# A change to a kernel

A Trainium2 kernel in raw Bass. Each change is traced through the code before it is run; then its result is given, and at the end why.

## The inputs

From the reference program:

~~~python
D_MODEL = 1024
BATCH = 1
SEQ = 512
DEPTH = 1
GRID_W = 64
CTX_LEN = 256
D_MIX = D_MODEL
C_CONV = D_MIX // 2
CONV_K = 31
N_HEADS = 8
QK_NOPE = 64
QK_ROPE = 32
V_DIM = 64
Q_LORA = 384
KV_LORA = 256
D_FF = 2816
FFN_K = 3
Q_BLOCK = 128
ROPE_THETA = 10000.0
LN_EPS = 1e-5
ALPHA = (2 * DEPTH) ** 0.25
BETA = (8 * DEPTH) ** -0.25
D_IN = 2 * C_CONV + Q_LORA + KV_LORA + QK_ROPE
SOFTMAX_SCALE = (QK_NOPE + QK_ROPE) ** -0.5
F32 = jnp.float32
RMS_EPS = 1e-6
N_ATTN_HEADS = 8
ATTN_HEAD_DIM = 64
ATTN_W = N_ATTN_HEADS * ATTN_HEAD_DIM
IDX_HEADS = 16
IDX_DIM = 32
IDX_Q = IDX_HEADS * IDX_DIM
TOPK_MAX = 256
Q_BLOCK_2 = 64
N_BUCKETS = 32
MAX_DISTANCE = 128
RWKV_HEADS = 8
RWKV_HEAD = 64
RWKV_W = RWKV_HEADS * RWKV_HEAD
DECAY_LORA = 64
ICLR_LORA = 64
GATE_LORA = 128
RWKV_IN = 3 * RWKV_W + DECAY_LORA + ICLR_LORA + GATE_LORA
GN_EPS = 64e-5
RWKV_START = 3 * ATTN_W + IDX_Q + IDX_DIM + IDX_HEADS
N_IN = RWKV_START + RWKV_IN + 2 * D_MODEL
N_EXPERTS = 64
N_GROUPS = 8
def setup_inputs(seed=0):
    out = dict(first_inputs(seed))
    for name, value in second_inputs(seed + 1).items():
        if name != "x":
            out[name + "_2"] = value
    return out
def setup_inputs(seed=0):
    import zlib
    import numpy as np
    out = dict(_drawn_inputs(seed))
    spreads = {}
    factors = {'conv_dw_b': 3.715,
     'conv_ln_b': 4.115,
     'q_norm_g': 5.28,
     'kv_norm_g': 3.186,
     'norm1_g_2': 3.768,
     'k_k_2': 64.0,
     'k_a_2': 5.123,
     'lnx_g_2': 36.528,
     'lnx_b_2': 44.16,
     'final_g_2': 7.494,
     'conv_ln_g': 2.814,
     'rel_bias_2': 5.876,
     'decay_up_2': 4.434,
     'norm2_g_2': 8.0,
     'router_bias_2': 7.524}
    for name, (base, spread) in spreads.items():
        noise = np.random.default_rng([zlib.crc32(name.encode()), seed]).standard_normal(out[name].shape)
        drawn = base * np.exp(spread * noise) if base else spread * noise
        out[name] = jnp.asarray(drawn.astype(out[name].dtype))
    for name, factor in factors.items():
        out[name] = (out[name] * factor).astype(out[name].dtype)
    return out
~~~

## The kernel

This version passes the check below. Parts that the changes do not touch are left out, as marked.

~~~python
from contextlib import ExitStack
import numpy as np
import concourse.bass as bass
from concourse import mybir
F32 = mybir.dt.float32
I32 = mybir.dt.int32
U32 = mybir.dt.uint32
ALU = mybir.AluOpType
ACT = mybir.ActivationFunctionType
AX = mybir.AxisListType
P = 128
D = 1024
KD = D // P
T = 512
# ... lines 15 to 35 left out
    at = 0
# ... lines 37 to 40 left out
NCOLS = _lay([
# ... lines 42 to 44 left out
    ("norm1_g_2", KD), ("tshift_mu_2", 14), ("decay_w0_2", 4), ("iclr_a0_2", 4),
    ("k_k_2", 4), ("k_a_2", 4), ("r_k_2", 4), ("lnx_g_2", 4), ("lnx_b_2", 4), ("ada_b_2", 2 * KD),
# ... lines 47 to 50 left out
        self.sem, self.n = ctx.enter_context(nc.semaphore(name)), 0
    def by(self, instruction, step=1):
        instruction.then_inc(self.sem, step)
        self.n += step
        return self.n
def link(engine, instruction, signal):
    engine.wait_ge(signal.sem, signal.by(instruction))
class Program:
    pass
class Memory:
    def __init__(self, tensor, size):
        self.tensor, self.free, self.place = tensor, [(0, size)], {}
    def buffer(self, name, shape):
        n = -(-int(np.prod(shape[1:])) // 8) * 8
        for i, (at, size) in enumerate(self.free):
# ... lines 66 to 77 left out
    def release(self, *names):
        for name in names:
            at, n, _ = self.place[name]
            self.free.append((at, n))
        merged = []
        for at, n in sorted(x for x in self.free if x[1]):
            if merged and merged[-1][0] + merged[-1][1] == at:
                merged[-1] = (merged[-1][0], merged[-1][1] + n)
            else:
                merged.append((at, n))
        self.free = merged
def setup(nc, ctx, dram):
    K = Program()
    K.dram = dram
    arena = ctx.enter_context(nc.sbuf_tensor("arena", [P, ARENA], F32))
    K.memory = Memory(arena, ARENA)
    K.dma_signal = lambda name: Signal(nc, ctx, name)
    sb = K.buffer = K.memory.buffer
    K.flag = lambda name: Signal(nc, ctx, name)
    K.ident = sb("ident", [P, P])
    K.ones = sb("ones", [P, P])
    K.cols = sb("cols", [P, NCOLS])
    K.ws = sb("ws", [P, 2, WS_COLS])
    K.mod = sb("mod", [P, MOD, 2])
    K.fold = sb("fold", [P, 8, KD])
    K.res = sb("res", [P, NT, D])
    K.row = sb("row", [P, 4, D])
    K.stats = sb("stats", [P, 6, 2, 6])
    K.mv = sb("mv", [P, 6, 2])
    K.rstd = sb("rstd", [P, 6])
    K.psum = ctx.enter_context(nc.psum_tensor("psum", [P, 8 * 512], F32))
    K.bank = [K.psum[:, 512 * i:512 * i + 512] for i in range(8)]
    K.ws_landed = [K.flag(f"ws_landed{i}") for i in range(2)]
    K.ws_issued = 0
    K.ws_freed = []
    K.ws_taken = 0
    K.act_step = K.flag("act_step")
    K.dve_step = K.flag("dve_step")
    K.pool_step = K.flag("pool_step")
    K.rows_landed = K.flag("rows_landed")
# ... lines 118 to 131 left out
    K.own = []
    K.ws_freed = [None] * len(K.ws_freed)
# ... lines 134 to 136 left out
    K.flag = signal
def col(K, name, i=0, n=1):
    return K.cols[:, COLS[name] + i:COLS[name] + i + n]
# ... lines 140 to 166 left out
def free(K, signal, value=None):
# ... lines 168 to 185 left out
def phase_modulate(nc, K, ctx):
    d, sb = K.dram, K.buffer
    K.h1 = K.buffer("h1", [P, KD, KEYS])
    K.stage = sb("ada_w_stage", [P, 4, WS_COLS])
    K.part = sb("ada_part", [P, 2, 512])
    cx = sb("cx", [P, NCT, D])
    K.vec, K.vec2, K.sel = sb("ada_vec", [P, KD, 32]), sb("ada_vec2", [P, KD, 32]), sb("ada_sel", [P, 2])
    K.sel_rows = sb("ada_sel_rows", [P, P])
    small = K.flag("small_landed")
    xin = [K.flag(f"x_landed{j}") for j in range(NT + NCT)]
    K.ada_in = [K.flag(f"ada_landed{i}") for i in range(4)]
# ... lines 197 to 206 left out
    with nc.Block() as block:
# ... lines 208 to 236 left out
        def _(sp):
            small.by(sp.dma_start(K.cols[:, :], d["cols"]), 16)
            small.by(sp.dma_start(K.ident[:, :], d["ident"]), 16)
# ... lines 240 to 248 left out
        def _(act):
            act.wait_ge(small.sem, 32)
            act.wait_ge(zeroed.sem, 2)
            act.activation(K.vec[:, :, 0], col(K, "c", 0, KD), ACT.Silu)
            act.activation(K.vec[:, :, 1], col(K, "c_ctx", 0, KD), ACT.Silu)
            silu.by(act.activation(K.vec2[:, :, 0], col(K, "c_2", 0, KD), ACT.Silu))
            act.wait_ge(var.sem, 1)
            root.by(act.activation(K.rstd[:, :], K.rstd[:, :], ACT.Sqrt))
# ... lines 257 to 262 left out
            for n in range(0, 2 * KD, 2):
                act.wait_ge(turned.sem, n + 1)
                moved[0].by(act.activation(K.h1[:, n // 2, 0:CTX], ring(n)[:, 0:CTX], ACT.Identity,
                                           bias=K.mod[:, SH1 + n // 2, 1:2], scale=K.mod[:, SC1 + n // 2, 1:2]))
# ... lines 267 to 272 left out
        def _(dve):
            dve.wait_ge(small.sem, 32)
# ... lines 275 to 277 left out
            for j, x in enumerate(tiles):
# ... lines 279 to 282 left out
            link(dve, dve.reciprocal(K.rstd[:, :], K.rstd[:, :]), K.dve_step)
            for j, x in enumerate(tiles):
                normed.by(dve.tensor_scalar(x, x, K.mv[:, j, 0:1], K.rstd[:, j:j + 1], ALU.subtract, ALU.mult))
            dve.wait_ge(summed.sem, 4)
            for v in range(2):
                link(dve, dve.tensor_tensor(K.mod[:, 0:2 * KD, v], sum_bank[:, :, v], col(K, "b_ada", 0, 2 * KD), ALU.add), K.dve_step)
# ... lines 289 to 292 left out
    K.memory.release("cx")
def phase_project(nc, K, ctx):
    d = K.dram
    sb = K.buffer
    K.vpad = sb("vpad", [P, 4, T + 2 * PAD])
    K.cq = sb("cq", [P, KQ, T])
    K.ckv = sb("ckv", [P, KKV, KEYS])
    K.kr = sb("kr", [P, KEYS])
    K.rope = sb("rope", [P, 2, T])
    sg, krs = sb("sg", [P, 4, T]), sb("krs", [P, T])
# ... lines 303 to 315 left out
    with nc.Block() as block:
        @block.tensor
        def _(pe):
# ... lines 319 to 342 left out
            for n, (tile, c, lo, size, _) in enumerate(latents):
# ... lines 344 to 378 left out
        def _(act):
# ... lines 380 to 386 left out
            for b in range(4):
                act.wait_ge(gate_mm.sem, b + 1)
                gate_sb.by(act.activation(sg[:, b, :], K.bank[b][:, :], ACT.Sigmoid))
# ... lines 390 to 395 left out
            for n, (_, _, _, size, out) in enumerate(latents):
# ... lines 397 to 408 left out
        def _(dve):
            for b in range(4):
                dve.wait_ge(gate_sb.sem, b + 1)
                dve.wait_ge(a_mm.sem, b + 1)
                a_sb.by(dve.tensor_tensor(K.vpad[:, b, PAD:PAD + T], K.bank[b][:, :], sg[:, b, :], ALU.mult))
            dve.wait_ge(summed.sem, ADA_TILES)
            link(dve, dve.tensor_tensor(K.mod[:, 2 * KD:MOD, 0], sum_bank[:, 2 * KD:MOD, 0], col(K, "b_ada", 2 * KD, MOD - 2 * KD), ALU.add), K.dve_step)
            link(dve, dve.tensor_scalar(K.fold[:, 0, :], K.mod[:, SC2:SC2 + KD, 0], 1.0, None, ALU.add), K.dve_step)
            link(dve, dve.tensor_tensor(K.fold[:, 1, :], K.fold[:, 0, :], col(K, "ln1_b", 0, KD), ALU.mult), K.dve_step)
            link(dve, dve.tensor_tensor(K.fold[:, 1, :], K.fold[:, 1, :], K.mod[:, SH2:SH2 + KD, 0], ALU.add), K.dve_step)
            link(dve, dve.tensor_tensor(K.fold[:, 0, :], K.fold[:, 0, :], col(K, "ln1_g", 0, KD), ALU.mult), K.dve_step)
# ... lines 420 to 426 left out
    K.memory.release("h1", "sg", "krs", "ada_w_stage", "gt")
def phase_mix(nc, K, ctx):
    d = K.dram
    sb = K.buffer
    K.cat = sb("cat", [P, KD, T])
# ... lines 432 to 451 left out
    mean_mm, cent, sq_c, var_mm, var, root_c, nrm = (sig(n) for n in (
# ... lines 453 to 469 left out
    with nc.Block() as block:
        @block.tensor
        def _(pe):
# ... lines 473 to 476 left out
            for i, (bank, lo, size) in enumerate(((1, 0, CTX), (2, CTX, T))):
# ... lines 478 to 484 left out
            for n, (inner, operands, size, _, _) in enumerate(jobs):
# ... lines 486 to 551 left out
        def _(act):
            sq_q.by(act.activation(sq[:, 0:KQ, :], K.cq[:, :, :], ACT.Square))
            sq_kv.by(act.activation(sq[:, 3, 0:512].rearrange("p (k n) -> p k n", k=2), K.ckv[:, :, 0:CTX], ACT.Square))
            act.wait_ge(ss.sem, 1)
            sq_kv.by(act.activation(sq[:, 0:KKV, :], K.ckv[:, :, CTX:KEYS], ACT.Square))
            for i, (_, lo, size) in enumerate(sum_banks):
                act.wait_ge(ms.sem, i + 1)
                buf = sq[:, 2, :] if i == 0 else rs[:, lo:lo + size]
                root.by(act.activation(buf, buf, ACT.Sqrt))
            for n, (_, _, size, dst, scale) in enumerate(jobs):
                act.wait_ge(mm.sem, n + 1)
                out.by(act.activation(dst, K.bank[3 + n % 5][:, 0:size], ACT.Copy, scale=scale))
            def exps(n):
# ... lines 565 to 567 left out
                ex.by(act.activation(prob[:, n % 2, :], S[n % 2], ACT.Exp, bias=nmax[:, n:n + 1], accum_out=rsum[:, n:n + 1]))
# ... lines 569 to 578 left out
            for k in range(4):
                act.wait_ge(cent.sem, k + 1)
                sq_c.by(act.activation(sq[:, k, :], conv[:, k, :], ACT.Square))
# ... lines 582 to 585 left out
            root_c.by(act.activation(rs[:, 0:T], rs[:, 0:T], ACT.Sqrt))
            for k in range(4):
                act.wait_ge(nrm.sem, k + 1)
                act.activation(K.cat[:, k, :], conv[:, k, :], ACT.Silu, bias=col(K, "conv_ln_b", k), scale=col(K, "conv_ln_g", k))
# ... lines 590 to 614 left out
        def _(dve):
            for i, (bank, lo, size) in enumerate(sum_banks):
# ... lines 617 to 620 left out
            for i, (bank, lo, size) in enumerate(sum_banks):
                dve.wait_ge(root.sem, i + 1)
                buf = sq[:, 2, :] if i == 0 else rs[:, lo:lo + size]
                link(dve, dve.reciprocal(buf, buf), K.dve_step)
                for k in range(KKV if i else KQ):
                    x = K.ckv[:, k, lo:lo + size] if i else K.cq[:, k, :]
                    g = col(K, "kv_norm_g" if i else "q_norm_g", k)
# ... lines 628 to 634 left out
            def taps(n):
                for k in range(4):
                    x, w = K.vpad[:, k, n:n + T], col(K, "conv_dw_w", CONV_K * k + n)
                    if n == 0:
                        tap.by(dve.tensor_scalar(conv[:, k, :], x, w, col(K, "conv_dw_b", k), ALU.mult, ALU.add))
# ... lines 640 to 645 left out
            def output(qt):
                dve.wait_ge(pv.sem, HEADS * (qt + 1))
                u = slice(HEADS * qt, HEADS * qt + HEADS)
                link(dve, dve.reciprocal(rsum[:, u], rsum[:, u]), K.dve_step)
# ... lines 650 to 662 left out
            for k in range(4):
                cent.by(dve.tensor_tensor(conv[:, k, :], conv[:, k, :], rs[:, 0:T], ALU.subtract))
# ... lines 665 to 668 left out
            link(dve, dve.reciprocal(rs[:, 0:T], rs[:, 0:T]), K.dve_step)
            for k in range(4):
                nrm.by(dve.tensor_tensor(conv[:, k, :], conv[:, k, :], rs[:, 0:T], ALU.mult))
    K.memory.release("sq", "rs", "qn", "qr", "qs", "kn", "v", "prob", "probT", "nmax", "rsum", "att", "vpad", "cq", "ckv", "kr", "rope")
def project_tokens(K, pe, lhs, tiles, per, mm, before=None):
# ... lines 674 to 690 left out
def phase_output(nc, K, ctx):
    d, sb, sig = K.dram, K.buffer, K.flag
    K.h = sb("h", [P, KD, T])
# ... lines 694 to 696 left out
    with nc.Block() as block:
# ... lines 698 to 706 left out
        def _(dve):
            for t in range(NT):
# ... lines 709 to 714 left out
                link(dve, dve.reciprocal(K.rstd[:, t:t + 1], K.rstd[:, t:t + 1]), K.dve_step)
                normed.by(dve.tensor_scalar(K.res[:, t, :], K.res[:, t, :], K.mv[:, t, 0:1], K.rstd[:, t:t + 1], ALU.subtract, ALU.mult))
        @block.scalar
        def _(act):
            for t in range(NT):
                act.wait_ge(var.sem, t + 1)
                root.by(act.activation(K.rstd[:, t:t + 1], K.rstd[:, t:t + 1], ACT.Sqrt))
            for k in range(KD):
                act.wait_ge(turned.sem, k + 1)
                moved.by(act.activation(K.h[:, k, :], K.bank[k % 4], ACT.Identity, bias=K.fold[:, 1, k:k + 1], scale=K.fold[:, 0, k:k + 1]))
    K.memory.release("gated", "cat")
def phase_ffn_up(nc, K, ctx):
    d, sb, sig = K.dram, K.buffer, K.flag
    K.hmid = sb("hmid", [P, NF, T])
    aw = sb("ada2_stage", [P, 2, WS_COLS])
    K.arow = sb("arow", [P, 4, D])
# ... lines 731 to 739 left out
    with nc.Block() as block:
# ... lines 741 to 776 left out
        def _(act):
# ... lines 778 to 781 left out
            for n in range(NF):
                if n >= 3:
                    act.wait_ge(done.sem, n - 2)
                for half in range(2):
                    act.wait_ge(summed.sem, 2 * n + half + 1)
                    seed.by(act.activation(conv[:, n % 3, half, :], K.bank[2 * (n % 3) + half], ACT.Identity, bias=taps[:, n, 4 * half + 3:4 * half + 4],
                                           scale=taps[:, n, 4 * half + 1:4 * half + 2]))
# ... lines 789 to 800 left out
        def _(dve):
# ... lines 802 to 804 left out
            for n in range(NF):
# ... lines 806 to 812 left out
                if j == 4:
                    dve.wait_ge(a2cols.sem, 4)
                    link(dve, dve.tensor_tensor(K.fold[:, 3, :], col_bank[:, 0:KD, 0], col(K, "ada_b_2", 0, KD), ALU.add), K.dve_step)
                    link(dve, dve.tensor_tensor(K.fold[:, 2, :], col_bank[:, KD:2 * KD, 0], col(K, "ada_b_2", KD, KD), ALU.add), K.dve_step)
                    link(dve, dve.tensor_scalar(K.fold[:, 2, :], K.fold[:, 2, :], 1.0, None, ALU.add), K.dve_step)
                    link(dve, dve.tensor_tensor(K.fold[:, 2, :], K.fold[:, 2, :], col(K, "norm1_g_2", 0, KD), ALU.mult), a2out)
# ... lines 819 to 855 left out
    K.memory.release("ffn_taps", "ffn_conv", "ada2_stage", "ada_part", "ada_vec", "ada_vec2", "ada_sel", "ada_sel_rows")
def phase_ffn_down(nc, K, ctx):
    d, sb, sig = K.dram, K.buffer, K.flag
# ... lines 859 to 865 left out
    with nc.Block() as block:
# ... lines 867 to 892 left out
        def _(dve):
            for t in range(NT):
# ... lines 895 to 901 left out
                link(dve, dve.reciprocal(K.rstd[:, t:t + 1], K.rstd[:, t:t + 1]), K.dve_step)
                dve.wait_ge(K.rows_landed.sem, K.rows_landed.n)
                link(dve, dve.scalar_tensor_tensor(out=x, in0=x, scalar=K.mv[:, t, 0:1], in1=K.row[:, 1, :], op0=ALU.subtract, op1=ALU.mult), K.dve_step)
                link(dve, dve.scalar_tensor_tensor(out=x, in0=x, scalar=K.rstd[:, t:t + 1], in1=K.row[:, 2, :], op0=ALU.mult, op1=ALU.add), normed)
            for t in range(NT):
# ... lines 907 to 909 left out
                link(dve, dve.reciprocal(K.rstd[:, t:t + 1], K.rstd[:, t:t + 1]), K.dve_step)
                scaled.by(dve.tensor_scalar(z[:, t, :], K.res[:, t, :], K.rstd[:, t:t + 1], None, ALU.mult))
        @block.scalar
        def _(act):
            for t in range(NT):
                act.wait_ge(var.sem, t + 1)
                root.by(act.activation(K.rstd[:, t:t + 1], K.rstd[:, t:t + 1], ACT.Sqrt))
            for t in range(NT):
                act.wait_ge(normed.sem, t + 1)
                squared.by(act.activation(z[:, t, :], K.res[:, t, :], ACT.Square, accum_out=K.rstd[:, t:t + 1]))
            for t in range(NT):
                act.wait_ge(ms.sem, t + 1)
                root2.by(act.activation(K.rstd[:, t:t + 1], K.rstd[:, t:t + 1], ACT.Sqrt))
            for k in range(KD):
                act.wait_ge(turned.sem, k + 1)
                moved.by(act.activation(K.h[:, k, :], K.bank[k % 4], ACT.Identity, bias=K.fold[:, 3, k:k + 1], scale=K.fold[:, 2, k:k + 1]))
    K.rows_expected = K.rows_landed.n
    K.memory.release("gated2", "z", "hmid")
ZQ, ZK, ZIQ, ZIK, ZR, ZKK, ZV, ZWA, ZG, ZIW = 0, 4, 8, 12, 13, 17, 21, 25, 26, 27
NZ = 28
TOE = 640
def phase_in2(nc, K, ctx):
    d, sb, sig = K.dram, K.buffer, K.flag
    K.z = sb("z2", [P, NZ, T])
    K.v2 = sb("v2", [P, NT, T])
    K.toe = sb("toe", [P, HEADS, T])
# ... lines 936 to 939 left out
    K.toe_dma = toe_dma
# ... lines 941 to 1024 left out
    K.memory.release("relb", "hot", "toe_line")
# ... lines 1026 to 1028 left out
def phase_sparse(nc, K, ctx):
    d, sb, sig = K.dram, K.buffer, K.flag
    K.att2 = sb("att2", [P, 4, T])
# ... lines 1032 to 1051 left out
    with nc.Block() as block:
# ... lines 1053 to 1108 left out
        def _(act):
            act.wait_ge(iw_mm.sem, 1)
            iw_out.by(act.activation(iw[:, :, :].rearrange("p t h -> p (t h)"), K.bank[7], ACT.Copy, scale=(IDX_HEADS * IDX_DIM) ** -0.5))
# ... lines 1112 to 1120 left out
            def exps(n):
# ... lines 1122 to 1125 left out
                for h in range(2):
                    ex.by(act.activation(prob[:, n % 2, h, 0:w], logit[:, n % 2, h, 0:w], ACT.Exp, bias=nmax[:, 2 * n + h:2 * n + h + 1],
# ... lines 1128 to 1136 left out
                o_sb.by(act.activation(K.att2[:, :, P * qt:P * qt + P], K.bank[6 + qt % 2].rearrange("p (c q) -> p c q", c=4), ACT.Copy))
            for n in range(UNITS + 2):
                if n < UNITS:
                    exps(n)
                if n >= 2:
                    turned(n - 2)
                if n >= PAIRS + 2 and (n - 2) % PAIRS == 1:
                    output((n - 2) // PAIRS - 1)
            output(NT - 1)
        @block.gpsimd
        def _(pool):
            K.toe_dma.by(pool.dma_start(d["toe_wide"][0:P * HEADS * TOE].rearrange("(p n) -> p n", p=P),
                                      d["toe_line"].rearrange("h t -> (h t)").partition_broadcast(P)), 16)
            for qt in range(1, NT):
                pool.wait_ge(ix_add.sem, IDX_HEADS * qt)
                b = score[:, P * qt:P * qt + P]
                diag.by(pool.affine_select(out=b, in_=b, compare_op=ALU.is_ge, fill=NEG, base=0, pattern=[[-1, P]], channel_multiplier=1))
                if qt == 1:
                    pool.wait_ge(K.toe_dma.sem, 32)
                    src = d["toe_wide"][P - 1:P - 1 + P * (HEADS * TOE - 1)].rearrange("(p n) -> p n", p=P)
                    for h in range(HEADS):
                        K.toe_dma.by(pool.dma_start(K.toe[:, h, :], src[:, TOE * h:TOE * h + T]), 16)
        @block.vector
        def _(dve):
            dve.wait_ge(iw_out.sem, 1)
            for qt in range(1, NT):
                w = keys(qt)
                for h in range(IDX_HEADS):
                    m = GROUPS_IX * (qt - 1) + h // 4
                    x = dots[:, m % 2, h % 4, 0:w]
                    dve.wait_ge(ix_act.sem, m + 1)
                    if h == 0:
                        ix_add.by(dve.tensor_scalar(score[:, 0:w], x, iw[:, qt, 0:1], None, ALU.mult))
                    else:
                        dve.wait_ge(ix_add.sem, ix_add.n)
                        ix_add.by(dve.scalar_tensor_tensor(out=score[:, 0:w], in0=x, scalar=iw[:, qt, h:h + 1],
                                                           in1=score[:, 0:w], op0=ALU.mult, op1=ALU.add))
                dve.wait_ge(diag.sem, qt)
                for r in range(TOPK // 8):
                    src = (left if r else score)[:, 0:w]
                    link(dve, dve.max(top[:, :], src), K.dve_step)
                    link(dve, dve.match_replace(left[:, 0:w], top[:, :], src, TAKEN), K.dve_step)
                m = masked[qt - 1]
                link(dve, dve.tensor_tensor(m[:, :], left[:, 0:w], score[:, 0:w], ALU.is_equal), K.dve_step)
                link(dve, dve.tensor_scalar(m[:, :], m[:, :], -1.0e30, None, ALU.mult), cut)
            dve.wait_ge(K.toe_dma.sem, 16 * (2 + HEADS))
            def logits(n):
                qt, p = divmod(n, PAIRS)
                w = keys(qt)
                x = logit[:, n % 2, :, 0:w]
                dve.wait_ge(s_mm.sem, n + 1)
                if n >= 2:
                    dve.wait_ge(ex.sem, 2 * (n - 1))
                link(dve, dve.scalar_tensor_tensor(out=x, in0=banks2(2 * (n % 2), w), scalar=ATT_SCALE, in1=K.toe[:, 2 * p:2 * p + 2, T - w:T],
                                                   op0=ALU.mult, op1=ALU.add), lg)
                if qt:
                    link(dve, dve.tensor_tensor(x, x, masked[qt - 1][:, :].unsqueeze(1).to_broadcast([P, 2, w]), ALU.add), K.dve_step)
                mx.by(dve.tensor_reduce(nmax[:, 2 * n:2 * n + 2], x, AX.X, ALU.max, negate=True))
            def norm(n):
                w = keys(n // PAIRS)
                dve.wait_ge(ex.sem, 2 * n + 2)
                link(dve, dve.reciprocal(rsum[:, 2 * n:2 * n + 2], rsum[:, 2 * n:2 * n + 2]), K.dve_step)
                x = prob[:, n % 2, :, 0:w]
                pn.by(dve.tensor_tensor(x, x, rsum[:, 2 * n:2 * n + 2].unsqueeze(2).to_broadcast([P, 2, w]), ALU.mult))
            for n in range(UNITS + 1):
                if n < UNITS:
                    logits(n)
                if n:
                    norm(n - 1)
    K.memory.release("iw", "masked1", "masked2", "masked3", "top", "nmax2", "rsum2", "v2", "toe")
C = P
NCH = T // C
SUB = 16
DECAY = float(np.exp(-0.5))
M_D, M_F, M_DT, M_S, M_I, M_BLOCK = range(6)
def phase_recur(nc, K, ctx):
    d, sb, sig = K.dram, K.buffer, K.flag
    row = K.row[:, :, :].rearrange("p a n -> p (a n)")
    ar = sb("ar", [P, 4, 2, T])
    bk = sb("bk", [P, 4, 2, T])
# ... lines 1217 to 1224 stand in the diff
    s = sig
    masks_in, shifted, inv_mu = s("masks_landed"), s("shifted"), s("inv_mu")
# ... lines 1227 to 1233 stand in the diff
        def _(sp):
            masks_in.by(sp.dma_start(masks[:, :, :], d["masks"]), 16)
            masks_in.by(sp.dma_start(ups[:, :, :], d["ups"]), 16)
            for n in [LANE * lane + t for lane in range(UNROLL) for t in range(8, LANE, NT)]:
                filled.by(sp.dma_start(d["expert_out"][n:n + NT].rearrange("b p n -> p b n"), K.res[:, :, :]), 16)
            sp.wait_ge(filled.sem, filled.n)
# ... lines 1240 to 1246 stand in the diff
                    pe.wait_ge(lo_w.sem, c)
# ... lines 1248 to 1285 stand in the diff
        @block.vector
# ... lines 1287 to 1293 stand in the diff
                dve.tensor_scalar(x[:, 0:1], x[:, 0:1], small[:, n:n + 1], None, ALU.mult).then_inc(K.dve_step.sem, 1)
# ... lines 1295 to 1327 stand in the diff
    tt = row[:, 2048:3072].rearrange("p (h t) -> p h t", h=HEADS)
    inv["Q"] = row[:, 2048:3072].rearrange("p (g n) -> p g n", g=2)
    gb = row[:, 3072:4096].rearrange("p (h t) -> p h t", h=HEADS)
    mh = K.ws[:, 0, 0:2048].rearrange("p (h m t) -> p h m t", h=HEADS, m=2)
    bkz = K.ws[:, 0, 2048:4096].rearrange("p (h m t) -> p h m t", h=HEADS, m=2)
    xu = K.ws[:, 1, 0:1024].rearrange("p (a t) -> p a t", a=2)
    state = K.ws[:, 1, 1024:1536].rearrange("p (q n) -> p q n", q=4)
    tm = K.z[:, ZWA:ZWA + 3, :]
    y = K.y = lambda c: zv[:, :, C * c:C * c + C]
    steps = [
        ("D'", "D", "D2", False), ("D", "D'", "D2'", False), ("D2'", "D2", "D4", False), ("D2", "D2'", "D4'", False), ("D4", "D4'", "D8'", False),
        ("D2'", "Q", "Q", True), ("D4'", "Q", "Q", True), ("D8'", "Q", "Q", True), ("Q", None, "D4'", False),
        ("D4'", "F", "D", False), ("F", "D4'", "D'", False), ("D'", "D", "D2", False), ("D", "D'", "D2'", False), ("D2", "D2'", "D4", False),
        ("D'", "Q", "Q", True), ("D2'", "Q", "Q", True), ("D4", "Q", "Q", True)]
    zero, bz_in = s("state_zeroed"), s("bkz_ready")
    pr_mm, pr_out, tr_pe, tr_out = s("products"), s("products_masked"), s("tm_turned"), s("tm_out")
    st_mm, st_act, st_dve = s("inverse_step"), s("inverse_copied"), s("inverse_added")
    x_mm, x_out, u_mm, u_out, y_mm, y_out, s_mm, s_out = (s(n) for n in ("x_mm", "x_out", "u_mm", "u_out", "y_mm", "y_out", "state_mm", "state_out"))
    adds = [i for i, x in enumerate(steps) if x[3]]
    copies = [i for i, x in enumerate(steps) if not x[3]]
    def after_step(engine, c, i, g):
        if steps[i][3]:
            engine.wait_ge(st_dve.sem, 2 * (len(adds) * c + adds.index(i)) + g + 1)
        else:
            engine.wait_ge(st_act.sem, 2 * (len(copies) * c + copies.index(i)) + g + 1)
    def maker(name, i):
        return max((j for j in range(i) if steps[j][2] == name), default=None)
    pair = lambda banks: K.psum[:, 512 * banks:512 * banks + 1024].rearrange("p (q h n) -> p q h n", q=4, h=2)
    halves = lambda ap: ap.rearrange("p (q h n) -> p q h n", q=4, h=2)
    with nc.Block() as block:
        @block.tensor
        def _(pe):
            for c in range(NCH):
                now = slice(C * c, C * c + C)
                if c:
                    pe.wait_ge(s_out.sem, c)
                    pe.wait_ge(y_out.sem, 2 * c)
                for j in range(3):
                    for q in range(4):
                        src = zv[:, q, now] if j == 2 else bk[:, q, j, now]
                        last = pe.transpose(K.bank[j][:, P * q:P * q + P], src, K.ident[:, :])
                    tr_pe.by(last)
                pe.wait_ge(bz_in.sem, c + 1)
                for j in range(2):
                    for q in range(4):
                        bank = K.bank[(3 + 4 * j + q) % 8]
                        if 4 * j + q >= 5:
                            pe.wait_ge(tr_out.sem, 3 * c + 4 * j + q - 4)
                        for h in range(2):
                            last = pe.matmul(bank[:, 256 * h:256 * h + 256], bkz[:, 2 * q + h, j, :], ar[:, q, :, now], start=True, stop=True)
                        pr_mm.by(last)
                for g in range(2):
                    pe.wait_ge(pr_out.sem, 10 * c + 2 * g + 2)
                    for h in range(4):
                        q = 2 * g + h // 2
                        last = pe.matmul(K.bank[3 + 2 * g][:, C * h:C * h + C], ar[:, q, 0, now], bkz[:, 4 * g + h, 0, :], start=True, stop=True)
                    pr_mm.by(last)
                pe.wait_ge(pr_out.sem, 10 * c + 10)
                for i, (left, right, _, _) in enumerate(steps):
                    for g in range(2):
                        if i >= 4:
                            after_step(pe, c, i - 4, g)
                        for name in (left, right):
                            if name is not None and maker(name, i) is not None:
                                after_step(pe, c, maker(name, i), g)
                        for h in range(4):
                            out, a = K.bank[(2 * i + g) % 8][:, C * h:C * h + C], inv[left][:, g, C * h:C * h + C]
                            if right is None:
                                last = pe.transpose(out, a, K.ident[:, :])
                            else:
                                last = pe.matmul(out, a, inv[right][:, g, C * h:C * h + C], start=True, stop=True)
                        st_mm.by(last)
                for g in range(2):
                    for i in range(len(steps) - 4, len(steps)):
                        after_step(pe, c, i, g)
                pe.wait_ge(zero.sem, 2)
                for h in range(HEADS):
                    q = h // 2
                    out = K.psum[:, P * h:P * h + P]
                    pe.matmul(out, mh[:, h, 0, :], tm[:, 2, P * q:P * q + P], start=True, stop=False)
                    last = pe.matmul(out, ar[:, q, 0, now], state[:, q, :], start=False, stop=True)
                x_mm.by(last)
                for h in range(HEADS):
# ... lines 1411 to 1413 left out
                    pe.matmul(out, ar[:, q, 1, now], state[:, q, :], start=False, stop=True)
# ... lines 1415 to 1431 left out
        def _(act):
            for c in range(NCH):
# ... lines 1434 to 1436 left out
                for n, i in enumerate(copies):
# ... lines 1438 to 1441 left out
        def _(pool):
            link(pool, pool.memset(bkz[:, :, :, :], 0.0), zero)
            link(pool, pool.memset(state[:, :, :], 0.0), zero)
            for c in range(NCH):
                if c:
                    pool.wait_ge(pr_mm.sem, 10 * c)
                for h in range(HEADS):
                    a = 64 * (h % 2)
                    link(pool, pool.tensor_copy(bkz[a:a + 64, h, :, :], bk[a:a + 64, h // 2, :, C * c:C * c + C]), K.pool_step if h < HEADS - 1 else bz_in)
        @block.vector
        def _(dve):
            spread_mask = lambda m, n: masks[:, m, :].unsqueeze(1).to_broadcast([P, n, P])
            for c in range(NCH):
                for n in range(8):
# ... lines 1456 to 1464 left out
                    else:
                        m = masks[:, M_S:M_S + 2, :].unsqueeze(1).to_broadcast([P, 2, 2, P])
# ... lines 1467 to 1484 left out
                for what, (mm, at, to, out) in enumerate(((x_mm, 0, xu[:, 0, :], x_out), (u_mm, 4, xu[:, 1, :], u_out), (y_mm, 6, y(c), y_out))):
# ... lines 1486 to 1501 left out
    K.memory.release("masks", "ar", "bk", "pc")
def phase_branches(nc, K, ctx):
    d, sb, sig = K.dram, K.buffer, K.flag
# ... lines 1505 to 1507 left out
    K.h2 = sb("h2", [P, NT, D])
    mean, rstd = sb("gn_mean", [P, 32]), sb("gn_rstd", [P, 32])
    bonus, gate, y = K.z[:, ZR:ZR + 4, :], K.z[:, ZKK:ZKK + 4, :], K.z[:, ZV:ZV + 4, :]
# ... lines 1511 to 1523 left out
    with nc.Block() as block:
        @block.tensor
        def _(pe):
            w = None
            for n, (kind, m) in enumerate(units):
# ... lines 1529 to 1564 left out
        def _(act):
            for n, (kind, m) in enumerate(units):
                if kind == "at" and m == 0:
                    act.wait_ge(gvar.sem, 1)
                    groot.by(act.activation(rstd[:, :], rstd[:, :], ACT.Sqrt))
# ... lines 1570 to 1572 left out
                if kind == "turn":
                    act_out.by(act.activation(rw[:, m, :], K.bank[n % 8], ACT.Identity, bias=col(K, "lnx_b_2", m), scale=col(K, "lnx_g_2", m)))
                else:
                    act_out.by(act.activation((sga if kind == "ga" else sgr)[:, m, :], K.bank[n % 8], ACT.Sigmoid))
            for t in range(NT):
                act.wait_ge(x2.sem, t + 1)
                squared.by(act.activation(K.h2[:, t, :], K.res[:, t, :], ACT.Square, accum_out=K.rstd[:, t:t + 1]))
                act.wait_ge(ms.sem, t + 1)
                root.by(act.activation(K.rstd[:, t:t + 1], K.rstd[:, t:t + 1], ACT.Sqrt))
# ... lines 1582 to 1585 left out
        def _(dve):
# ... lines 1587 to 1589 left out
            link(dve, dve.tensor_tensor(yg, yg, spread_group(mean[:, :]), ALU.subtract), K.dve_step)
# ... lines 1591 to 1594 left out
            link(dve, dve.reciprocal(rstd[:, :], rstd[:, :]), K.dve_step)
            gnormed.by(dve.tensor_tensor(yg, yg, spread_group(rstd[:, :]), ALU.mult))
            for n, (kind, m) in enumerate(units):
                if kind == "turn":
                    read(dve, n)
                    link(dve, dve.tensor_tensor(rw[:, m, :], rw[:, m, :], bonus[:, m, :], ALU.add), K.dve_step)
                    rw_ready.by(dve.tensor_tensor(rw[:, m, :], rw[:, m, :], gate[:, m, :], ALU.mult))
# ... lines 1602 to 1608 left out
            for t in range(NT):
# ... lines 1610 to 1616 left out
                link(dve, dve.reciprocal(K.rstd[:, t:t + 1], K.rstd[:, t:t + 1]), K.dve_step)
                link(dve, dve.scalar_tensor_tensor(out=K.h2[:, t, :], in0=x, scalar=K.rstd[:, t:t + 1], in1=K.arow[:, 2, :], op0=ALU.mult, op1=ALU.mult), K.dve_step)
                scaled.by(dve.tensor_tensor(K.h2[:, t, :], K.h2[:, t, :], K.arow[:, 1, :], ALU.add))
    K.memory.release("sq_gn", "gated3", "h2", "gn_mean", "gn_rstd", "z2", "att2")
EXPERTS, GROUPS, TOP_GROUPS, TOP = 64, 8, 4, 8
# ... lines 1622 to 1628 left out
RC_LOWER, RC_TOKEN, RC_LANE, RC_TRIP, RC_ROW, RC_TWOS, RC_EXPERT, RC_COUNT, RC_N = 0, 64, 68, 69, 70, 71, 103, 167, 295
def phase_route(nc, K, ctx):
    d, sb, sig = K.dram, K.buffer, K.flag
    w_r, bias, const, tri = sb("router_w", [P, KD, EXPERTS]), sb("router_bias", [P, EXPERTS]), sb("route_const", [P, RC_N]), sb("tri", [P, P])
    K.shared = sb("shared", [P, NT, D])
    K.weight, slot_f = sb("weight", [P, NT, TOP]), sb("slot_f", [P, NT, TOP])
    K.slot = sb("slot", [P, NT * TOP]).bitcast(U32)
    K.table = sb("block_table", [1, BLOCKS + 8]).bitcast(I32)
    K.tok = sb("block_tokens", [P, BLOCKS + 8]).bitcast(U32)
    K.source = sb("lane_sources", [P, LANES * LANE]).bitcast(U32)
# ... lines 1639 to 1654 left out
    small, lg_mm, expo, r_step = sig("router_landed"), sig("logits_summed"), sig("router_exp"), sig("route_step")
# ... lines 1656 to 1661 left out
    K.steps_at = steps_at
    with nc.Block() as block:
        @block.sync
        def _(sp):
            small.by(sp.dma_start(w_r[:, :, :], d["router_w"].rearrange("p (k e) -> p k e", e=EXPERTS)), 16)
            small.by(sp.dma_start(bias[:, :], d["router_bias"].partition_broadcast(P)), 16)
            small.by(sp.dma_start(const[:, :], d["route_const"]), 16)
            small.by(sp.dma_start(tri[:, :], d["masks"][:, M_S, :]), 16)
# ... lines 1670 to 1672 left out
        def _(pe):
            pe.wait_ge(small.sem, 64)
# ... lines 1675 to 1716 left out
        def _(act):
            act.wait_ge(lg_mm.sem, 1)
            expo.by(act.activation(sc[:, :, :].rearrange("p t e -> p (t e)"), K.bank[0][:, 0:NT * EXPERTS], ACT.Exp, scale=-1.0))
# ... lines 1720 to 1730 left out
        def _(dve):
# ... lines 1732 to 1734 left out
            dve.wait_ge(small.sem, 64)
            dve.wait_ge(expo.sem, 1)
            step(ts(sc[:, :, :], sc[:, :, :], 1.0, None, ALU.add))
            step(dve.reciprocal(sc[:, :, :], sc[:, :, :]))
            step(tt(ch[:, :, :], sc[:, :, :], bias[:, :].unsqueeze(1).to_broadcast([P, NT, EXPERTS]), ALU.add))
# ... lines 1740 to 1766 left out
            step(dve.reciprocal(tot[:, :], tot[:, :]))
# ... lines 1768 to 1788 left out
            step(tt(half[:, :], half[:, :], full[:, :], ALU.subtract))
            step(stt(out=few[:, :], in0=full[:, :], scalar=0.5, in1=half[:, :], op0=ALU.is_lt, op1=ALU.mult))
            step(tt(many[:, :], half[:, :], few[:, :], ALU.subtract))
            scan(few_end, few)
            scan(hend, many)
            step(stt(out=hat[:, :], in0=hend[:, :], scalar=few_end[:, last:], in1=many[:, :], op0=ALU.add, op1=ALU.subtract))
            step(stt(out=got[:, :], in0=hat[:, :], scalar=N2, in1=many[:, :], op0=ALU.is_ge, op1=ALU.mult))
            step(tt(full[:, :], full[:, :], got[:, :], ALU.add))
            step(tt(many[:, :], many[:, :], got[:, :], ALU.subtract))
            scan(fend, full)
            step(tt(hat[:, :], hat[:, :], many[:, :], ALU.mult))
            step(tt(few_end[:, :], few_end[:, :], few[:, :], ALU.subtract))
# ... lines 1801 to 1806 left out
            step(tt(base[:, :], fend[:, :], full[:, :], ALU.subtract))
            step(stt(out=jump[:, :], in0=hat[:, :], scalar=1.0, in1=fend[:, :], op0=ALU.mult, op1=ALU.subtract))
# ... lines 1809 to 1865 left out
            for t in range(NT):
                low = part[:, 0, TOP * t:TOP * t + TOP].unsqueeze(2).to_broadcast([P, TOP, P])
                step(tt(within[:, t, :, :], count.unsqueeze(1).to_broadcast([P, TOP, P]), low, ALU.is_equal))
# ... lines 1869 to 1883 left out
    K.memory.release("router_w", "router_bias", "route_const", "tri", "slot_f", "r_score", "r_choice", "r_tmp", "r_sel", "r_top2", "r_gs", "r_gsel",
# ... lines 1885 to 1887 left out
def phase_experts(nc, K, ctx):
    d, sb, sig = K.dram, K.buffer, K.flag
# ... lines 1890 to 1924 left out
        at = s + off
# ... lines 1926 to 2070 left out
    K.memory.release("e_gu", "e_down", "e_x", "e_xt", "e_g", "e_h", "e_ht", "e_out", "e_rows", "e_weight_rows", "e_wait_for")
def phase_combine(nc, K, ctx):
    d, sb, sig = K.dram, K.buffer, K.flag
# ... lines 2074 to 2083 left out
    with nc.Block() as block:
# ... lines 2085 to 2107 left out
        def _(dve):
            for t in range(NT):
# ... lines 2110 to 2127 left out
                link(dve, dve.reciprocal(K.rstd[:, t:t + 1], K.rstd[:, t:t + 1]), K.dve_step)
# ... lines 2129 to 2131 left out
        def _(act):
            for t in range(NT):
                for j in range(ON_PE):
                    diag_in.by(act.activation(diag[:, t, j, :], K.ident[:, :], ACT.Copy, scale=K.weight[:, t, j:j + 1]))
            for t in range(NT):
                act.wait_ge(x3.sem, t + 1)
                squared.by(act.activation(out[:, t, :], K.res[:, t, :], ACT.Square, accum_out=K.rstd[:, t:t + 1]))
                act.wait_ge(ms.sem, t + 1)
                root.by(act.activation(K.rstd[:, t:t + 1], K.rstd[:, t:t + 1], ACT.Sqrt))
# ... lines 2141 to 2148 left out
def build(nc, d, upto=99):
    d["w_in"] = [d["w_in0"][0], d["w_in0"][1], d["w_in_q"], d["w_in_kv"]]
    with ExitStack() as ctx, ExitStack() as owner:
        K = setup(nc, ctx, d)
        K.own = []
        for n, phase in enumerate(PHASES[:upto]):
# ... lines 2155 to 2194 left out
def lay_out(**inputs):
    a = {k: np.asarray(v) for k, v in inputs.items()}
    for k in list(a):
# ... lines 2198 to 2265 left out
    o["masks"] = np.stack([same & (i < j), ~same & (i < j), same & (i > j), i < j, i <= j, i // 64 == j // 64], axis=1).astype(np.float32)
# ... lines 2267 to 2282 left out
~~~

## The check

Each version is built for the chip and then run in the instruction-level simulator with its race detector on. The run must end, and the outputs must be finite and agree with the reference within bounds. A version can fail by a data race, a semaphore race, a deadlock, NaN or inf, wrong values, a read of memory that it has not written, or a refusal by the build. The simulator fills memory that was never written with NaN and refuses most reads of bytes that still belong to an earlier tile. The race detector takes semaphore waits and drains, with what follows from them, as order. Queue order serves between TensorE's matmuls and transposes, except in the row-tile case below; on another engine it does not order a compute instruction's write after an earlier compute instruction's read, whatever the distance. It also counts as data races, when nothing orders them, two engines on one PSUM bank and 32-partition quadrant, reads included; two matmuls from different row tiles of one tiling mode into one bank and quadrant; and two Pool instructions in which different Q7 cores both read or both write the same 16 partitions, the cores being counted from each operand's start partition. A wait on an engine's compute instruction covers its earlier compute instructions. Most reads of SBUF or PSUM bytes last written under another tensor's name are refused, padding included.

## Change 1, to the kernel above

~~~diff
--- before.py
+++ after.py
@@ -1217,8 +1217,12 @@
     low = K.z[:, 0:13, :].rearrange("p a t -> p (a t)")
     masks = sb("masks", [P, 6, P])
     ups = K.z[:, 8:11, :]
-    sg, av, cs, t1, t2, pe_ = (low[:, T * i:T * i + T] for i in range(6))
-    starts, xw = low[:, T * 6:T * 7], low[:, T * 7:T * 8]
+    tile = lambda i: low[:, T * i:T * i + T]
+    second = sb("second_r", [P, 2, T])
+    sg, av, cs, pe_ = (tile(0), tile(11)), (tile(1), tile(12)), (tile(2), second[:, 0, :]), (tile(5), second[:, 1, :])
+    t1, t2, starts, xw = tile(3), tile(4), tile(6), tile(7)
+    norm_bank = [K.bank[b] for b in (3, 5, 6, 7)]
+    SHIFTS = [12, 13] + list(range(4, 8)) + list(range(4)) + list(range(8, 12))
     small = sb("small_r", [P, 18])
     pc = sb("pc", [P, 4, NCH])
     zr, zk, zv = K.z[:, ZR:ZR + 4, :], K.z[:, ZKK:ZKK + 4, :], K.z[:, ZV:ZV + 4, :]
@@ -1227,7 +1231,7 @@
     tanh, lo_mm, lo_a, lo_w = s("tanh_done"), s("lora_summed"), s("lora_a_out"), s("lora_w_out")
     gsig, g_mm, g_out = s("gate_sigmoid"), s("gate_summed"), s("gate_out")
     cumul, cmin, expd = s("decay_cumulated"), s("decay_before"), s("decay_exps")
-    ksq, ss_mm, nrm, made = s("k_squared"), s("k_squares_summed"), s("k_norm"), s("chunk_operands")
+    ksq, ss_mm, floored, nrm, made = s("k_squared"), s("k_squares_summed"), s("k_squares_floored"), s("k_norm"), s("chunk_operands")
     bo_in, bo_mm, filled = s("bonus_in"), s("bonus_summed"), s("expert_out_filled")
     with nc.Block() as block:
         @block.sync
@@ -1240,7 +1244,7 @@
         @block.tensor
         def _(pe):
             pe.wait_ge(masks_in.sem, 32)
-            for c in range(4):
+            def lora(c):
                 if c == 0:
                     pe.wait_ge(tanh.sem, 2)
                 else:
@@ -1248,38 +1252,58 @@
                     pe.wait_ge(lo_a.sem, c)
                 pe.matmul(K.bank[0], ups[:, 0, P * c:P * c + P], xw, start=True, stop=True)
                 lo_mm.by(pe.matmul(K.bank[1], ups[:, 1, P * c:P * c + P], xw, start=True, stop=True))
+            def gate(c):
                 if c == 0:
                     pe.wait_ge(gsig.sem, 1)
                 else:
                     pe.wait_ge(g_out.sem, c)
                 g_mm.by(pe.matmul(K.bank[2], ups[:, 2, P * c:P * c + P], K.z[:, ZG, :], start=True, stop=True))
+            lora(0)
+            gate(0)
+            for c in range(4):
                 pe.wait_ge(ksq.sem, c + 1)
-                ss_mm.by(pe.matmul(K.bank[3], masks[:, M_BLOCK, :], t1, start=True, stop=True))
+                ss_mm.by(pe.matmul(norm_bank[c], masks[:, M_BLOCK, :], ar[:, c, 0, :], start=True, stop=True))
+            for c in range(4):
+                if c < 3:
+                    lora(c + 1)
                 pe.wait_ge(bo_in.sem, c + 1)
                 bo_mm.by(pe.matmul(K.bank[4], masks[:, M_BLOCK, :], t1, start=True, stop=True))
+                if c < 3:
+                    gate(c + 1)
         @block.scalar
         def _(act):
-            act.wait_ge(shifted.sem, 14)
+            act.wait_ge(shifted.sem, 2)
             act.activation(xw[0:64, :], K.z[0:64, ZWA, :], ACT.Tanh).then_inc(tanh.sem, 1)
             tanh.by(act.activation(xw[64:P, :], K.z[64:P, ZWA, :], ACT.Copy))
             gsig.by(act.activation(K.z[:, ZG, :], K.z[:, ZG, :], ACT.Sigmoid))
-            for c in range(4):
+            def rates(c):
                 act.wait_ge(lo_mm.sem, c + 1)
-                if c:
-                    act.wait_ge(made.sem, c)
-                lo_w.by(act.activation(sg, K.bank[0], ACT.Sigmoid, bias=col(K, "decay_w0_2", c)))
-                lo_a.by(act.activation(av, K.bank[1], ACT.Sigmoid, bias=col(K, "iclr_a0_2", c)))
-                ksq.by(act.activation(t1, zk[:, c, :], ACT.Square, scale=col(K, "k_k_2", c)))
-                act.wait_ge(ss_mm.sem, c + 1)
-                nrm.by(act.activation(t2, K.bank[3], ACT.Sqrt))
-                act.wait_ge(cumul.sem, c + 1)
-                act.activation(ar[:, c, 1, :], cs, ACT.Exp, scale=-DECAY).then_inc(expd.sem, 1)
-                act.activation(bk[:, c, 1, :], cs, ACT.Exp, scale=DECAY).then_inc(expd.sem, 1)
-                act.wait_ge(cmin.sem, c + 1)
-                act.activation(ar[:, c, 0, :], pe_, ACT.Exp, scale=-DECAY).then_inc(expd.sem, 1)
+                if c >= 2:
+                    act.wait_ge(made.sem, c - 1)
+                lo_w.by(act.activation(sg[c % 2], K.bank[0], ACT.Sigmoid, bias=col(K, "decay_w0_2", c)))
+                lo_a.by(act.activation(av[c % 2], K.bank[1], ACT.Sigmoid, bias=col(K, "iclr_a0_2", c)))
+            def gate_out(c):
                 act.wait_ge(g_mm.sem, c + 1)
                 act.wait_ge(made.sem, c + 1)
                 g_out.by(act.activation(zk[:, c, :], K.bank[2], ACT.Copy))
+            rates(0)
+            for c in range(4):
+                act.wait_ge(shifted.sem, 3 + c)
+                ksq.by(act.activation(ar[:, c, 0, :], zk[:, c, :], ACT.Square, scale=col(K, "k_k_2", c)))
+            act.wait_ge(floored.sem, 4)
+            link(act, act.activation(bk[:, :, 0, :], bk[:, :, 0, :], ACT.Ln), nrm)
+            nrm.by(act.activation(bk[:, :, 0, :], bk[:, :, 0, :], ACT.Exp, scale=-0.5))
+            for c in range(4):
+                act.wait_ge(cumul.sem, c + 1)
+                act.activation(ar[:, c, 1, :], cs[c % 2], ACT.Exp, scale=-DECAY).then_inc(expd.sem, 1)
+                act.activation(bk[:, c, 1, :], cs[c % 2], ACT.Exp, scale=DECAY).then_inc(expd.sem, 1)
+                act.wait_ge(cmin.sem, c + 1)
+                act.activation(ar[:, c, 0, :], pe_[c % 2], ACT.Exp, scale=-DECAY).then_inc(expd.sem, 1)
+                if c < 3:
+                    rates(c + 1)
+                if c:
+                    gate_out(c - 1)
+            gate_out(3)
         @block.gpsimd
         def _(pool):
             pass
@@ -1287,7 +1311,7 @@
         def _(dve):
             link(dve, dve.tensor_scalar(small[:, 0:14], col(K, "tshift_mu_2", 0, 14), -1.0, 1.0, ALU.mult, ALU.add), inv_mu)
             link(dve, dve.tensor_scalar(small[:, 14:18], col(K, "k_a_2", 0, 4), -1.0, 1.0, ALU.mult, ALU.add), inv_mu)
-            for n in [12, 13] + list(range(12)):
+            for at, n in enumerate(SHIFTS):
                 x = K.z[:, ZR + n, :]
                 t = (t1, t2)[n % 2]
                 link(dve, dve.tensor_tensor(t[:, 0:T - 1], x[:, 0:T - 1], x[:, 1:T], ALU.subtract), K.dve_step)
@@ -1295,33 +1319,39 @@
                 K.dve_step.n += 1
                 shifted.by(dve.scalar_tensor_tensor(out=x[:, 1:T], in0=t[:, 0:T - 1], scalar=col(K, "tshift_mu_2", n), in1=x[:, 1:T],
                                                     op0=ALU.mult, op1=ALU.add))
+                if at == 9:
+                    for c in range(4):
+                        dve.wait_ge(ss_mm.sem, c + 1)
+                        floored.by(dve.tensor_scalar(bk[:, c, 0, :], norm_bank[c], 1e-24, None, ALU.max))
             dve.wait_ge(K.dve_step.sem, K.dve_step.n)
             dve.wait_ge(shifted.sem, 14)
             link(dve, dve.memset(starts, 1.0), K.dve_step)
             link(dve, dve.memset(starts.rearrange("p (c t) -> p c t", c=NCH)[:, :, 0:1], 0.0), K.dve_step)
+            def decay(c):
+                dve.wait_ge(lo_w.sem, c + 1)
+                link(dve, dve.tensor_tensor_scan(cs[c % 2], starts, sg[c % 2], 0.0, ALU.mult, ALU.add), cumul)
+                link(dve, dve.tensor_tensor(pe_[c % 2], cs[c % 2], sg[c % 2], ALU.subtract), cmin)
+            decay(0)
+            dve.wait_ge(nrm.sem, 2)
             for c in range(4):
-                dve.wait_ge(lo_w.sem, c + 1)
-                link(dve, dve.tensor_tensor_scan(cs, starts, sg, 0.0, ALU.mult, ALU.add), cumul)
-                link(dve, dve.tensor_tensor(pe_, cs, sg, ALU.subtract), cmin)
-                dve.wait_ge(nrm.sem, c + 1)
-                link(dve, dve.tensor_scalar(t2, t2, 1e-12, None, ALU.max), K.dve_step)
-                link(dve, dve.reciprocal(t2, t2), K.dve_step)
-                link(dve, dve.scalar_tensor_tensor(out=t2, in0=zk[:, c, :], scalar=col(K, "k_k_2", c), in1=t2, op0=ALU.mult, op1=ALU.mult), K.dve_step)
+                key, a = bk[:, c, 0, :], av[c % 2]
+                link(dve, dve.scalar_tensor_tensor(out=key, in0=zk[:, c, :], scalar=col(K, "k_k_2", c), in1=key, op0=ALU.mult, op1=ALU.mult), K.dve_step)
                 dve.wait_ge(lo_a.sem, c + 1)
-                link(dve, dve.tensor_scalar(t1, av, col(K, "k_a_2", c), small[:, 14 + c:15 + c], ALU.mult, ALU.add), K.dve_step)
-                dve.wait_ge(ss_mm.sem, c + 1)
+                link(dve, dve.tensor_scalar(t1, a, col(K, "k_a_2", c), small[:, 14 + c:15 + c], ALU.mult, ALU.add), K.dve_step)
                 link(dve, dve.tensor_tensor(zk[:, c, :], zk[:, c, :], t1, ALU.mult), K.dve_step)
                 link(dve, dve.scalar_tensor_tensor(out=t1, in0=zr[:, c, :], scalar=col(K, "r_k_2", c), in1=zk[:, c, :], op0=ALU.mult, op1=ALU.mult), bo_in)
                 dve.wait_ge(expd.sem, 3 * c + 3)
                 link(dve, dve.tensor_copy(pc[:, c, :], ar[:, c, 1, :].rearrange("p (c t) -> p c t", c=NCH)[:, :, C - 1]), K.dve_step)
-                link(dve, dve.scalar_tensor_tensor(out=ar[:, c, 0, :], in0=ar[:, c, 0, :], scalar=-1.0, in1=t2, op0=ALU.mult, op1=ALU.mult), K.dve_step)
+                link(dve, dve.scalar_tensor_tensor(out=ar[:, c, 0, :], in0=ar[:, c, 0, :], scalar=-1.0, in1=key, op0=ALU.mult, op1=ALU.mult), K.dve_step)
                 link(dve, dve.tensor_tensor(ar[:, c, 1, :], ar[:, c, 1, :], zr[:, c, :], ALU.mult), K.dve_step)
-                link(dve, dve.tensor_tensor(t2, t2, av, ALU.mult), K.dve_step)
-                link(dve, dve.tensor_tensor(bk[:, c, 0, :], t2, bk[:, c, 1, :], ALU.mult), K.dve_step)
+                link(dve, dve.tensor_tensor(key, key, a, ALU.mult), K.dve_step)
+                link(dve, dve.tensor_tensor(key, key, bk[:, c, 1, :], ALU.mult), K.dve_step)
                 link(dve, dve.tensor_tensor(bk[:, c, 1, :], bk[:, c, 1, :], zk[:, c, :], ALU.mult), K.dve_step)
+                if c < 3:
+                    decay(c + 1)
                 dve.wait_ge(bo_mm.sem, c + 1)
                 link(dve, dve.tensor_tensor(zr[:, c, :], K.bank[4], zv[:, c, :], ALU.mult), made)
-    K.memory.release("small_r")
+    K.memory.release("small_r", "second_r")
     inv = {name: low[:, 1024 * i:1024 * i + 1024].rearrange("p (g n) -> p g n", g=2) for i, name in enumerate(("D", "D'", "F", "D2", "D2'", "D4"))}
     inv["D4'"] = row[:, 0:1024].rearrange("p (g n) -> p g n", g=2)
     inv["D8'"] = row[:, 1024:2048].rearrange("p (g n) -> p g n", g=2)
~~~

### Trace

1. Hunks in order.
 - Buffers: `tile(i)` names `low` slots. New `second_r` is [P, 2, T]. `sg` = tiles 0/11, `av` = 1/12, `cs` = tile 2 and `second[:, 0]`, `pe_` = tile 5 and `second[:, 1]`. `t1, t2, starts, xw` = tiles 3, 4, 6, 7. `norm_bank` = banks 3, 5, 6, 7, and `SHIFTS` gives the new order.
 - Semaphores: `floored` is added.
 - PE: `lora(c)` (banks 0, 1), `gate(c)` (bank 2), four norm matmuls first, then a loop of lora(c+1), bonus (bank 4), gate(c+1).
 - ACT: first wait is `shifted` 2. `rates`, `gate_out`, four squares into `ar[:, c, 0]`, Ln and Exp on `bk[:, :, 0]`, then a staggered loop.
 - DVE: new shift order, floors after `at == 9`, `decay(c)` hoisted, `key` in place of `t2`.
 - Release of `second_r`.

2. Slots. `ups` fills K.z slots 8 to 10, and `low` has slots 0 to 12. Tiles 11 and 12 therefore avoid `ups` and stay below ZR = 13. `second_r` takes 4 KiB per partition. ARENA is in left-out lines, so no total can be formed. Each half of `second` is written by the scan and the subtract of decay(1) before ACT reads it. No overlap is found.

3. Does `act.wait_ge(shifted.sem, 2)` cover what ACT reads? SHIFTS = 12, 13, 4, 5, 6, 7, 0, 1, 2, 3, 8, 9, 10, 11. The first two are slots 25 (ZWA) and 26 (ZG). The column-0 write precedes each `shifted` instruction on DVE, and a wait covers earlier instructions. `shifted` 3+c reaches n = 4+c, slot 17+c, which is `zk[:, c]`. Closed by those counts.

4. Do the shift temporaries still alternate? n%2 gives 0,1,0,1,0,1,0,1,0,1,0,1,0,1. Before t1 is rewritten for n = 4, the linked subtract of n = 13 has been waited on, which covers the last read of t1 for n = 12. The order holds for the others too.

5. The norm chain. ACT squares into `ar[:, c, 0]`, and `ksq` reaches c+1. PE writes `norm_bank[c]`, and `ss_mm` reaches c+1. DVE, after ten shifts, waits for `ss_mm` c+1 and writes `bk[:, c, 0]`, taking `floored` to 4. ACT waits for 4, then Ln is linked to `nrm` 1, Exp makes 2, and DVE waits for 2. Each bank has one writer and one reader, ordered. The later Exp over `ar[:, c, 0]` comes after `floored` 4, which follows all PE reads. Values: max(ss, 1e-24) to the power -0.5 equals 1/max(sqrt(ss), 1e-12). ln(1e-24) is about -55.3 and exp(27.6) about 1e12, both finite. Ln comes from ScalarE's activation list. This part holds.

6. Does the chain start without a cycle? PE lora(0) needs `tanh` 2 and gate(0) needs `gsig` 1, both issued by ACT before rates(0). rates(0) waits for `lo_mm` 1, given by lora(0). The squares need `shifted` up to 6, reached before DVE's `ss_mm` wait at ten shifts. It starts.

7. Reuse of paired buffers. rates(2) rewrites `sg[0]` and `av[0]` after `made` 1, the end of DVE's c = 0. decay(2) rewrites `cs[0]` and `pe_[0]` in DVE's c = 1, after `expd` 6, which covers the ACT reads of c = 0. `t1` is rewritten in c = 1 after `bo_mm` 1. No unordered access is seen.

8. Semaphore order of the staggered loops, by hand. PE after the norms:
 - c = 0: lora(1) waits `lo_w` 1 and `lo_a` 1, then raises `lo_mm` to 2. The bonus waits `bo_in` 1. gate(1) then executes `pe.wait_ge(g_out.sem, c)` with c = 1.
 - c = 1: lora(2) raises `lo_mm` to 3, then bonus 1, then gate(2) waits `g_out` 2.
 ACT:
 - c = 0: three exps, rates(1) waits `lo_mm` 2. `if c:` is false, so there is no gate_out.
 - c = 1: three exps, then `if c < 3: rates(c + 1)`, so rates(2) waits `lo_mm` 3. Only after it comes `gate_out(c - 1)`, that is gate_out(0), which makes `g_out` 1.

9. Can anything else raise `g_out` to 1 or `lo_mm` to 3? `g_out.by` stands only in `gate_out`, and its first call is at ACT c = 1 behind rates(2). `lo_mm.by` stands only in `lora`: lora(0) gives 1, lora(1) gives 2, and lora(2) is behind gate(1) on PE. Thus PE at gate(1) needs `g_out` 1, which lies behind ACT's wait for `lo_mm` 3, which lies behind PE's gate(1). The cycle is closed.

10. Is either wait passed another way? Waits precede the work on the same instruction stream, and control does not skip. TensorE's reorder window, per the Trainium skill's tensor engine page, only pulls LDWEIGHTS ahead; matmuls stay in program order. lora(2) cannot overtake. DVE meanwhile finishes c = 0: `bo_mm` 1 is given before gate(1), so `made` reaches 1. decay(1) gets `lo_w` 2. In c = 1 it gets `nrm`, `lo_a` 2 and `expd` 6, then decay(2) waits `lo_w` 3, which is inside rates(2). DVE stalls too.

11. Remaining places. DVE's last wait in each pass, `bo_mm` c+1, has no cycle of its own. The bonus matmul keeps bank 4 apart from the norm banks; bank 4 is rewritten for c+1 after `bo_in` c+2, which follows DVE's read of it.

12. Weighing. The norm chain, slots, and double buffers stand on their waits. The cycle between gate(1) and rates(2) does not depend on timing, and every schedule meets it in the second pass of ACT's loop. No printed race, bad value or build rule precedes it. The forecast is a deadlock, with PE, ACT and then DVE waiting for ever.

Verdict before the run: it deadlocks (chance of passing: 3 in 100).

### Result

The version deadlocked.

~~~text
DeadlockException: Deadlock detected!
simulate(): machine quiescent with 11 timeline(s) still parked — deadlock:
  Core 0: ACT waits for PE, PE waits for ACT.
  The program has branches, so an instruction said to be still to come may never run.
  Core 0: ACT is stuck at I-5705 (EventSemaphore, just before kernel.py:1283): lora_summed (Sem231) is 2 and must be >= 3. PE I-5655 (Matmult, kernel.py:1254) would add 1, but comes 3 instructions after I-5651, where PE is stuck; 1 more instruction would add to it.
  Core 0: PE is stuck at I-5651 (Matmult, kernel.py:1260): gate_out (Sem236) is 0 and must be >= 1. ACT I-5710 (Activation, kernel.py:1288) would add 1, but comes 5 instructions after I-5705, where ACT is stuck; 3 more instructions would add to it.
  Core 0: DVE is stuck at I-5871 (TensorScalarPtr, kernel.py:1332): lora_w_out (Sem233) is 2 and must be >= 3. ACT I-5706 (Activation, kernel.py:1283) would add 1, but comes 2 instructions after I-5705, where ACT is stuck; 1 more instruction would add to it.
  Core 0: SP is stuck at I-5945 (EventSemaphore, just after kernel.py:1242): barrier_Pool_Activation_PE_DVE_SP_release (Sem97) is 0 and must be >= 1. PL I-5948 (EventSemaphore, just before kernel.py:1473) would add 4, but comes 1 instruction after I-5947, where PL is stuck; 6 more inst
~~~

## Trying a fix

Steps 8 and 9 found it: ACT waits in `rates(2)` for `lora_summed` 3 (at 2), PE in `gate(1)` for `gate_out` 1 (at 0), DVE in `decay(2)` for `lora_w_out` 3. `gate_out(c - 1)` must precede `rates(c + 1)`; swapping them keeps the PE stagger. The SP line is cut.

~~~diff
--- before.py
+++ after.py
@@ -1300,8 +1300,8 @@
                 act.wait_ge(cmin.sem, c + 1)
                 act.activation(ar[:, c, 0, :], pe_[c % 2], ACT.Exp, scale=-DECAY).then_inc(expd.sem, 1)
+                if c:
+                    gate_out(c - 1)
                 if c < 3:
                     rates(c + 1)
-                if c:
-                    gate_out(c - 1)
             gate_out(3)
         @block.gpsimd
~~~

At ACT c = 1, `gate_out(0)` needs `g_mm` 1 and `made` 1, and both come without `rates(2)`. It frees `gate(1)`, then `lora(2)`, then `rates(2)` and `decay(2)`. At c = 2, `made` 2 needs only the bonus that PE issues before `gate(2)`; c = 3 follows likewise. No count, wait or buffer changes. The remaining risk is a race or wrong value later in the phase that the deadlock hid. Chance of passing: 88 in 100.

The patched version passed the check.

The run confirms that swapping the two calls ends the deadlock; the version was not run on a chip. The patch cures the fault and drops no wait. Each `rates(c + 1)` from c = 1 now stands behind the copy in `gate_out(c - 1)`. One detail of the forecast is false: "`made` 2 needs only the bonus". It also needs `expd` 6 and, through decay(2), `lo_w` 3, which ACT gives at c = 1.

## Why change 1 failed

A wait holds back what follows it on its queue, so two queues must take their mutual waits in compatible orders. Before the change PE ran gate(c) before lora(c + 1), and ACT copied the gate at the end of trip c, before the next trip's `lo_mm` wait. The Trainium skill's page on debugging hangs lists unsatisfiable semaphore waits among the causes of hangs, so a chip would hang as well (not run).

The trace in hindsight. The forecast before the first run, a deadlock, was right, and steps 8 and 9 decided it. The patched version's pass agrees with them.

Step 10 has a small false detail: "In c = 1 it gets `nrm`". `dve.wait_ge(nrm.sem, 2)` stands before the loop and is passed once, after decay(0). The finding does not rest on it.

Step 2 left the ARENA total open because its lines are left out. The failing version ran in the simulator, so its build found room for `second_r`. The norm chain and the paired buffers also ran through to the end in the patched version, with outputs within bounds.

To carry over. When a change splits one per-trip chain into staggered helpers on two engines, write each queue's calls in order with their semaphore values until the pattern of the trips repeats. Then check, for each call that feeds another engine's wait, that no wait in front of it can be met only by work behind that other wait. A wait in front of the call closes no such cycle otherwise, as the waits for `g_mm` 1 and `made` 1 in `gate_out(0)` do not.
